# MoBA attention: layout of the decode score rows and synchronisation of the prompt heads' value pipeline

A Trainium2 kernel in raw Bass, reviewed for correctness before it was run.

## The reference

~~~python
import math
import jax, jax.numpy as jnp
from jax import lax
import numpy as np
D_MODEL = 2048
BATCH = 1
SEQ = 256
DEPTH = 1
DEC_BATCH = 8
DEC_SEQ = 1
PAST_LEN = 2048
PAGE_SIZE = 128
HEAD_DIM = 128
H_DN = 8
H_MOBA = 8
W_DN = H_DN * HEAD_DIM
W_MOBA = H_MOBA * HEAD_DIM
W_MIX = W_DN + W_MOBA
CONV_W = 4
CONV_CH = 3 * W_DN
DN_CHUNK = 64
MOBA_BLOCK = 256
MOBA_TOPK = 3
MOBA_Q_CHUNK = 16
N_BUCKETS = 32
MAX_DISTANCE = 128
N_MEM = 256
H_X = 4
W_X = H_X * HEAD_DIM
D_FF = -(-(8 * D_MODEL) // (3 * 256)) * 256
ALPHA = (2 * DEPTH) ** 0.25
BETA_INIT = (8 * DEPTH) ** -0.25
LN_EPS = 1e-5
RMS_EPS = 1e-6
L2_EPS = 1e-6
OFF_ZA = 3 * W_DN
OFF_BA = 4 * W_DN
OFF_AA = OFF_BA + H_DN
OFF_QB = OFF_AA + H_DN
OFF_KB = OFF_QB + W_MOBA
OFF_VB = OFF_KB + W_MOBA
W_IN_COLS = OFF_VB + W_MOBA
kernel_name = 'hybrid_gdn_moba_decoder_step'
def layer_norm(x, g, b):
    xf = x.astype(jnp.float32)
    mu = xf.mean(-1, keepdims=True)
    var = jnp.square(xf - mu).mean(-1, keepdims=True)
    return ((xf - mu) * lax.rsqrt(var + LN_EPS) * g.astype(jnp.float32) + b.astype(jnp.float32)).astype(x.dtype)
def post_norm(x, sub, g, b):
    return layer_norm(ALPHA * x + sub, g, b)
def l2norm(x):
    return x * lax.rsqrt(jnp.sum(x * x, -1, keepdims=True) + L2_EPS)
def short_conv(x_pad, w):
    T = x_pad.shape[1] - (CONV_W - 1)
    y = sum(w[j] * x_pad[:, j:j + T] for j in range(CONV_W))
    return jax.nn.silu(y)
def dn_prep(conv_out, ba, aa, a_log, dt_bias):
    B, T, _ = conv_out.shape
    c = conv_out.astype(jnp.float32)
    q = l2norm(c[..., :W_DN].reshape(B, T, H_DN, HEAD_DIM)) * HEAD_DIM ** -0.5
    k = l2norm(c[..., W_DN:2 * W_DN].reshape(B, T, H_DN, HEAD_DIM))
    v = c[..., 2 * W_DN:].reshape(B, T, H_DN, HEAD_DIM)
    beta = jax.nn.sigmoid(ba.astype(jnp.float32))
    g = -jnp.exp(a_log.astype(jnp.float32)) * jax.nn.softplus(
        aa.astype(jnp.float32) + dt_bias.astype(jnp.float32))
    return q, k, v, beta, g
def gated_delta_chunked(q, k, v, beta, g):
    B, T, H, D = q.shape
    C = DN_CHUNK
    NC = T // C
    def blk(x):
        return jnp.moveaxis(x.reshape((B, NC, C) + x.shape[2:]), 3, 1)
    q, k, v, beta, g = blk(q), blk(k), blk(v), blk(beta), blk(g)
    gc = jnp.cumsum(g, axis=-1)
    pos = jnp.arange(C)
    tri_incl = pos[:, None] >= pos[None, :]
    tri_strict = pos[:, None] > pos[None, :]
    decay = jnp.exp(jnp.where(tri_incl, gc[..., :, None] - gc[..., None, :], -jnp.inf))
    kbeta = k * beta[..., None]
    L = jnp.where(tri_strict, jnp.einsum('bhncd,bhned->bhnce', kbeta, k) * decay, 0.0)
    rhs = jnp.concatenate([v * beta[..., None], kbeta * jnp.exp(gc)[..., None]], -1)
    sol = lax.linalg.triangular_solve(L, rhs, left_side=True, lower=True, unit_diagonal=True)
    u0, kcum = sol[..., :D], sol[..., D:]
    qk = jnp.einsum('bhncd,bhned->bhnce', q, k) * decay
    q_dec = q * jnp.exp(gc)[..., None]
    k_dec = k * jnp.exp(gc[..., -1:] - gc)[..., None]
    g_last = jnp.exp(gc[..., -1])
    def step(S, xs):
        u0_c, kcum_c, qk_c, qd_c, kd_c, gl_c = xs
        u = u0_c - jnp.einsum('bhcd,bhde->bhce', kcum_c, S)
        o = jnp.einsum('bhcd,bhde->bhce', qd_c, S) + jnp.einsum('bhce,bhed->bhcd', qk_c, u)
        S = S * gl_c[..., None, None] + jnp.einsum('bhcd,bhce->bhde', kd_c, u)
        return S, o
    xs = (jnp.moveaxis(u0, 2, 0), jnp.moveaxis(kcum, 2, 0), jnp.moveaxis(qk, 2, 0),
          jnp.moveaxis(q_dec, 2, 0), jnp.moveaxis(k_dec, 2, 0), jnp.moveaxis(g_last, 2, 0))
    S0 = jnp.zeros((B, H, D, D), jnp.float32)
    S, o = lax.scan(step, S0, xs)
    o = jnp.transpose(o, (1, 0, 3, 2, 4)).reshape(B, T, H, D)
    return o, S
def gated_delta_recurrent(S, q, k, v, beta, g):
    def step(S, xs):
        q_t, k_t, v_t, b_t, g_t = xs
        S = S * jnp.exp(g_t)[..., None, None]
        u = b_t[..., None] * (v_t - jnp.einsum('bhde,bhd->bhe', S, k_t))
        S = S + jnp.einsum('bhd,bhe->bhde', k_t, u)
        o = jnp.einsum('bhde,bhd->bhe', S, q_t)
        return S, o
    xs = (jnp.moveaxis(q, 1, 0), jnp.moveaxis(k, 1, 0), jnp.moveaxis(v, 1, 0),
          jnp.moveaxis(beta, 1, 0), jnp.moveaxis(g, 1, 0))
    S, o = lax.scan(step, S, xs)
    return jnp.moveaxis(o, 0, 1), S
def gated_rmsnorm(o, z, w):
    B, T = o.shape[:2]
    o = o * lax.rsqrt(jnp.mean(o * o, -1, keepdims=True) + RMS_EPS) * w.astype(jnp.float32)
    return o.reshape(B, T, W_DN) * jax.nn.silu(z.astype(jnp.float32))
def t5_bucket(dist):
    d = jnp.maximum(dist, 0)
    max_exact = N_BUCKETS // 2
    ratio = jnp.log(jnp.maximum(d, max_exact).astype(jnp.float32) / max_exact) / math.log(MAX_DISTANCE / max_exact)
    large = jnp.minimum(max_exact + (ratio * (N_BUCKETS - max_exact)).astype(jnp.int32), N_BUCKETS - 1)
    return jnp.where(d < max_exact, d, large)
def moba_qkv(proj):
    B, T = proj.shape[:2]
    q = proj[..., OFF_QB:OFF_KB].reshape(B, T, H_MOBA, HEAD_DIM)
    k = proj[..., OFF_KB:OFF_VB].reshape(B, T, H_MOBA, HEAD_DIM)
    v = proj[..., OFF_VB:W_IN_COLS].reshape(B, T, H_MOBA, HEAD_DIM)
    return q, k, v
def moba_blocks(k, v):
    B, L, H, D = k.shape
    NB = -(-L // MOBA_BLOCK)
    pad = ((0, 0), (0, NB * MOBA_BLOCK - L), (0, 0), (0, 0))
    kb = jnp.pad(k, pad).reshape(B, NB, MOBA_BLOCK, H, D).transpose(0, 3, 1, 2, 4)
    vb = jnp.pad(v, pad).reshape(B, NB, MOBA_BLOCK, H, D).transpose(0, 3, 1, 2, 4)
    kmean = kb.astype(jnp.float32).mean(3)
    return kb, vb, kmean
def moba_attend(q, kb, vb, kmean, q_pos, rel_bias):
    B, Q, H, D = q.shape
    NB = kb.shape[2]
    K = min(MOBA_TOPK, NB)
    qf = q.astype(jnp.float32)
    own = q_pos // MOBA_BLOCK
    gate = jnp.einsum('bqhd,bhnd->bqhn', qf, kmean)
    past = jnp.arange(NB)[None, :] < own[:, None]
    gate = jnp.where(past[None, :, None, :], gate, -jnp.inf)
    top_s, top_i = lax.top_k(gate, K)
    sel_ok = jnp.isfinite(top_s)
    idx = jnp.concatenate([top_i, jnp.broadcast_to(own[None, :, None, None], (B, Q, H, 1))], -1)
    bi = jnp.arange(B)[:, None, None, None]
    hi = jnp.arange(H)[None, None, :, None]
    kg = kb[bi, hi, idx].astype(jnp.float32)
    vg = vb[bi, hi, idx].astype(jnp.float32)
    s = jnp.einsum('bqhd,bqhtkd->bqhtk', qf, kg) * HEAD_DIM ** -0.5
    kpos = idx[..., None] * MOBA_BLOCK + jnp.arange(MOBA_BLOCK)
    dist = q_pos[None, :, None, None, None] - kpos
    ok = jnp.concatenate([jnp.broadcast_to(sel_ok[..., None], (B, Q, H, K, MOBA_BLOCK)),
                          dist[..., K:, :] >= 0], axis=3)
    s = s + rel_bias.astype(jnp.float32)[t5_bucket(dist), jnp.arange(H)[None, None, :, None, None]]
    s = jnp.where(ok, s, -jnp.inf)
    p = jax.nn.softmax(s.reshape(B, Q, H, -1), axis=-1).reshape(s.shape)
    return jnp.einsum('bqhtk,bqhtkd->bqhd', p, vg)
def moba_prompt(q, kb, vb, kmean, rel_bias):
    B, S, H, D = q.shape
    qc = q.reshape(B, S // MOBA_Q_CHUNK, MOBA_Q_CHUNK, H, D).transpose(1, 0, 2, 3, 4)
    pos = jnp.arange(S, dtype=jnp.int32).reshape(-1, MOBA_Q_CHUNK)
    o = lax.map(lambda a: moba_attend(a[0], kb, vb, kmean, a[1], rel_bias), (qc, pos))
    return o.transpose(1, 0, 2, 3, 4).reshape(B, S, H, D)
def merge_groups(oa, ob, w_out_l, dtype):
    B, T = oa.shape[:2]
    o = jnp.concatenate([oa, ob.reshape(B, T, W_MOBA)], -1).astype(dtype)
    return o @ w_out_l
def prompt_mixer(x, w_in_l, conv_w, a_log, dt_bias, norm_w, w_out_l, rel_bias):
    proj = x @ w_in_l
    x_pad = jnp.pad(proj[..., :CONV_CH], ((0, 0), (CONV_W - 1, 0), (0, 0)))
    conv_state = x_pad[:, -(CONV_W - 1):]
    q, k, v, beta, g = dn_prep(short_conv(x_pad, conv_w), proj[..., OFF_BA:OFF_AA],
                               proj[..., OFF_AA:OFF_QB], a_log, dt_bias)
    oa, S_fin = gated_delta_chunked(q, k, v, beta, g)
    oa = gated_rmsnorm(oa, proj[..., OFF_ZA:OFF_BA], norm_w)
    qb, kb, vb = moba_qkv(proj)
    kbl, vbl, kmean = moba_blocks(kb, vb)
    ob = moba_prompt(qb, kbl, vbl, kmean, rel_bias)
    return merge_groups(oa, ob, w_out_l, x.dtype), kb, vb, S_fin, conv_state
def sample_mixer(x, k_pool, v_pool, page_table, S0, conv_state, w_in_l, conv_w, a_log, dt_bias,
                 norm_w, w_out_l, rel_bias):
    B, T, _ = x.shape
    proj = x @ w_in_l
    x_pad = jnp.concatenate([conv_state.astype(proj.dtype), proj[..., :CONV_CH]], 1)
    new_conv = x_pad[:, -(CONV_W - 1):]
    q, k, v, beta, g = dn_prep(short_conv(x_pad, conv_w), proj[..., OFF_BA:OFF_AA],
                               proj[..., OFF_AA:OFF_QB], a_log, dt_bias)
    oa, S_new = gated_delta_recurrent(S0.astype(jnp.float32), q, k, v, beta, g)
    oa = gated_rmsnorm(oa, proj[..., OFF_ZA:OFF_BA], norm_w)
    qb, kb, vb = moba_qkv(proj)
    past_k = k_pool[page_table].reshape(B, -1, H_MOBA, HEAD_DIM)
    past_v = v_pool[page_table].reshape(B, -1, H_MOBA, HEAD_DIM)
    past_len = past_k.shape[1]
    k_full = jnp.concatenate([past_k, kb.astype(past_k.dtype)], 1)
    v_full = jnp.concatenate([past_v, vb.astype(past_v.dtype)], 1)
    kbl, vbl, kmean = moba_blocks(k_full, v_full)
    q_pos = past_len + jnp.arange(T, dtype=jnp.int32)
    ob = moba_attend(qb, kbl, vbl, kmean, q_pos, rel_bias)
    return merge_groups(oa, ob, w_out_l, x.dtype), kb, vb, S_new, new_conv
def mem_kv(mem, w_kv):
    B = mem.shape[0]
    kv = mem @ w_kv
    return (kv[..., :W_X].reshape(B, N_MEM, H_X, HEAD_DIM),
            kv[..., W_X:].reshape(B, N_MEM, H_X, HEAD_DIM))
def cross_attend(h, mk, mv, w_q, w_o):
    B, T, _ = h.shape
    q = (h @ w_q).reshape(B, T, H_X, HEAD_DIM).astype(jnp.float32)
    s = jnp.einsum('bthd,bnhd->bhtn', q, mk.astype(jnp.float32)) * HEAD_DIM ** -0.5
    p = jax.nn.softmax(s, axis=-1)
    o = jnp.einsum('bhtn,bnhd->bthd', p, mv.astype(jnp.float32)).reshape(B, T, W_X).astype(h.dtype)
    return o @ w_o
def swiglu(h, w1, w2):
    gu = h @ w1
    return (jax.nn.silu(gu[..., :D_FF]) * gu[..., D_FF:]) @ w2
def setup_inputs(seed: int = 0) -> dict:
    key = jax.random.key(seed)
    ks = jax.random.split(key, 24)
    f32 = jnp.float32
    n_pages = PAST_LEN // PAGE_SIZE
    n_used = DEC_BATCH * n_pages
    n_pool = n_used + max(1, n_used // 4)
    def nrm(k, shape, scale=1.0):
        return scale * jax.random.normal(k, shape, f32)
    page_table = jax.random.permutation(ks[6], n_pool)[:n_used].reshape(DEC_BATCH, n_pages).astype(jnp.int32)
    dt = jnp.exp(jax.random.uniform(ks[10], (DEPTH, H_DN), f32, math.log(1e-3), math.log(1e-1)))
    return {
        'x_prompt': nrm(ks[0], (BATCH, SEQ, D_MODEL)),
        'x_sample': nrm(ks[1], (DEC_BATCH, DEC_SEQ, D_MODEL)),
        'cache_k': nrm(ks[2], (DEPTH, n_pool, PAGE_SIZE, H_MOBA, HEAD_DIM)),
        'cache_v': nrm(ks[3], (DEPTH, n_pool, PAGE_SIZE, H_MOBA, HEAD_DIM)),
        'cache_mem_k': nrm(ks[4], (DEPTH, DEC_BATCH, N_MEM, H_X, HEAD_DIM)),
        'cache_mem_v': nrm(ks[5], (DEPTH, DEC_BATCH, N_MEM, H_X, HEAD_DIM)),
        'state_dn': nrm(ks[7], (DEPTH, DEC_BATCH, H_DN, HEAD_DIM, HEAD_DIM), 0.1),
        'state_conv': nrm(ks[8], (DEPTH, DEC_BATCH, CONV_W - 1, CONV_CH)),
        'page_table': page_table,
        'mem_prompt': nrm(ks[9], (BATCH, N_MEM, D_MODEL)),
        'w_in': nrm(ks[11], (DEPTH, D_MODEL, W_IN_COLS), D_MODEL ** -0.5),
        'dn_conv_w': nrm(ks[12], (DEPTH, CONV_W, CONV_CH), CONV_W ** -0.5),
        'dn_a_log': jnp.log(jax.random.uniform(ks[13], (DEPTH, H_DN), f32, 1.0, 16.0)),
        'dn_dt_bias': dt + jnp.log(-jnp.expm1(-dt)),
        'dn_norm_w': 1.0 + nrm(ks[14], (DEPTH, HEAD_DIM), 0.1),
        'w_out': nrm(ks[15], (DEPTH, W_MIX, D_MODEL), W_MIX ** -0.5 * BETA_INIT),
        'rel_bias': nrm(ks[16], (N_BUCKETS, H_MOBA), 0.2),
        'x_wq': nrm(ks[17], (DEPTH, D_MODEL, W_X), D_MODEL ** -0.5),
        'x_wkv': nrm(ks[18], (DEPTH, D_MODEL, 2 * W_X), D_MODEL ** -0.5),
        'x_wo': nrm(ks[19], (DEPTH, W_X, D_MODEL), W_X ** -0.5 * BETA_INIT),
        'ffn_w1': nrm(ks[20], (DEPTH, D_MODEL, 2 * D_FF), D_MODEL ** -0.5),
        'ffn_w2': nrm(ks[21], (DEPTH, D_FF, D_MODEL), D_FF ** -0.5 * BETA_INIT),
        'ln_g': 1.0 + nrm(ks[22], (DEPTH, 3, D_MODEL), 0.05),
        'ln_b': nrm(ks[23], (DEPTH, 3, D_MODEL), 0.02),
    }
def reference(x_prompt, x_sample, cache_k, cache_v, cache_mem_k, cache_mem_v, state_dn, state_conv,
              page_table, mem_prompt, w_in, dn_conv_w, dn_a_log, dn_dt_bias, dn_norm_w, w_out, rel_bias,
              x_wq, x_wkv, x_wo, ffn_w1, ffn_w2, ln_g, ln_b):
    xp, xs = x_prompt, x_sample
    kp_l, vp_l, ks_l, vs_l, mkp_l, mvp_l, sp_l, ss_l, cp_l, cs_l = [], [], [], [], [], [], [], [], [], []
    for l in range(DEPTH):
        mix_p, kp, vp, sp, cp = prompt_mixer(xp, w_in[l], dn_conv_w[l], dn_a_log[l], dn_dt_bias[l],
                                             dn_norm_w[l], w_out[l], rel_bias)
        mix_s, k_s, v_s, s_s, c_s = sample_mixer(xs, cache_k[l], cache_v[l], page_table, state_dn[l],
                                                 state_conv[l], w_in[l], dn_conv_w[l], dn_a_log[l],
                                                 dn_dt_bias[l], dn_norm_w[l], w_out[l], rel_bias)
        xp = post_norm(xp, mix_p, ln_g[l, 0], ln_b[l, 0])
        xs = post_norm(xs, mix_s, ln_g[l, 0], ln_b[l, 0])
        mkp, mvp = mem_kv(mem_prompt, x_wkv[l])
        xp = post_norm(xp, cross_attend(xp, mkp, mvp, x_wq[l], x_wo[l]), ln_g[l, 1], ln_b[l, 1])
        xs = post_norm(xs, cross_attend(xs, cache_mem_k[l], cache_mem_v[l], x_wq[l], x_wo[l]),
                       ln_g[l, 1], ln_b[l, 1])
        xp = post_norm(xp, swiglu(xp, ffn_w1[l], ffn_w2[l]), ln_g[l, 2], ln_b[l, 2])
        xs = post_norm(xs, swiglu(xs, ffn_w1[l], ffn_w2[l]), ln_g[l, 2], ln_b[l, 2])
        kp_l.append(kp); vp_l.append(vp); ks_l.append(k_s); vs_l.append(v_s)
        mkp_l.append(mkp); mvp_l.append(mvp)
        sp_l.append(sp.astype(x_prompt.dtype)); ss_l.append(s_s.astype(state_dn.dtype))
        cp_l.append(cp); cs_l.append(c_s)
    return (xp, xs, jnp.stack(kp_l), jnp.stack(vp_l), jnp.stack(ks_l), jnp.stack(vs_l),
            jnp.stack(mkp_l), jnp.stack(mvp_l), jnp.stack(sp_l), jnp.stack(ss_l),
            jnp.stack(cp_l), jnp.stack(cs_l))
_drawn_inputs = setup_inputs
def setup_inputs(seed=0):
    import zlib
    import numpy as np
    out = dict(_drawn_inputs(seed))
    spreads = {}
    factors = {'cache_k': 2.869, 'cache_v': 2.725, 'rel_bias': 4.353, 'dn_norm_w': 2.701}
    for name, (base, spread) in spreads.items():
        noise = np.random.default_rng([zlib.crc32(name.encode()), seed]).standard_normal(out[name].shape)
        drawn = base * np.exp(spread * noise) if base else spread * noise
        out[name] = __import__('jax').numpy.asarray(drawn.astype(out[name].dtype))
    for name, factor in factors.items():
        out[name] = (out[name] * factor).astype(out[name].dtype)
    return out
~~~

## The kernel before

This version passed the check below.

Parts that the change does not touch are left out, as marked.

~~~python
from contextlib import ExitStack
import math
import numpy as np
import concourse.bass as bass
from concourse import mybir
F32 = mybir.dt.float32
F32R = mybir.dt.float32r
I32 = mybir.dt.int32
U32 = mybir.dt.uint32
ACT = mybir.ActivationFunctionType
ALU = mybir.AluOpType
AXX = mybir.AxisListType.X
ds = bass.ds
P = 128
D_MODEL = 2048
KC = D_MODEL // P
SEQ = 256
NSAMP = 8
T = SEQ + NSAMP
H = 8
HX = 4
N_MEM = 256
PAST = 2048
PAGE = 128
PAGES = PAST // PAGE
BLOCKS = PAST // 256
TOPK = 3
D_FF = 5632
CONV_W = 4
W_IN_COLS = 7184
ALPHA = 2.0 ** 0.25
SCALE = P ** -0.5
LN_EPS, RMS_EPS, L2_EPS = 1e-5, 1e-6, 1e-6
NEG = -1e30
LEVELS = 7
SMALL = 5
CONV_ROWS = NSAMP * (CONV_W - 1) * 24
PARTS = 4
K_RING = 8
OHW = 384
_C = {}
# ... lines 42 to 47 left out
C_COLS = _at
# ... lines 49 to 95 left out
def build(nc, a, o):
    ctx = ExitStack()
    with ctx:
        def sb(name, shape, dt=F32, stack=ctx):
            return stack.enter_context(nc.sbuf_tensor(name, shape, dt))
        def sem(name):
            return ctx.enter_context(nc.semaphore(name))
        def steps(name, names, start=0):
            return Steps(sem(name), names, start)
        gr_scratch = nc.dram_tensor("gr_scratch", (H, OHW), F32).ap()
        u_scratch = nc.dram_tensor("u_scratch", (NSAMP, H, P), F32).ap()
        C = sb("C", [P, C_COLS])
# ... lines 108 to 134 left out
        sbeta = sb("sbeta", [P, NSAMP, H], stack=mix)
        brow = sb("brow", [64, 130], stack=mix)
        ptab_i = sb("ptab_i", [64, PAGES], I32, mix)
        ptab = sb("ptab", [64, PAGES], stack=mix)
# ... lines 139 to 141 left out
        picked = sb("picked", [64, TOPK, BLOCKS], stack=mix)
        sraw = sb("sraw", [P, PAST], stack=mix)
        pj_flat = pj[:].rearrange("p a n -> p (a n)")
        x_in = pj_flat[:, 0:KC * T].rearrange("p (k n) -> p k n", k=KC)
# ... lines 146 to 207 left out
        LEVELS_AT = _C["levels"][0]
# ... lines 209 to 215 left out
        V_SLOT = 8 * P
        ATT = 4 * V_SLOT
# ... lines 218 to 228 left out
        v_rooms = [(pj_flat, 8 * T), (pj_flat, 16 * T)] + [(kring_flat, i * V_SLOT) for i in range(4)]
        v_rooms += [(sraw, 0), (sraw, V_SLOT), (z_flat, 0)]
        v_pages = [span(x, at_, V_SLOT) for x, at_ in v_rooms]
        v_index = span(C, _C["onehot_p"][0], 48).bitcast(U32)
# ... lines 233 to 237 left out
        HALF = 4 * P
# ... lines 239 to 289 left out
        psum_g = ctx.enter_context(nc.psum_tensor("psum_g", [P, 2, 512], F32))
        M = ctx.enter_context(nc.psum_tensor("M", [P, 6, 512], F32))
# ... lines 292 to 302 left out
        s_act = steps("s_act", [f"{n}{g}" for g in range(PARTS) for n in ("hx", "hw", "hv")] + ["h2", "abt", "beta", "exp", "ln1", "ea", "ngc", "eg", "dtot", "kdec",
            "sdec", "sbeta", "beta2", "ghc", "ptab", "gr", "brow"])
        s_dve = steps("s_dve", [f"{n}{g}" for g in range(PARTS) for n in ("lx", "lw", "lv")] + ["l2", "sel1", "sel2", "sel", "ab", "y", "mn", "sp", "g", "gsp", "bsp", "tot", "bdec",
            "cv0", "cv1", "cv1a", "cv2", "cv2a"])
# ... lines 307 to 312 left out
        a_pool = steps("a_pool", ["edge"])
        n_act, n_pe, n_dve = (steps(f"n_{e}", names) for e, names in (("act", ["sq", "log", "rsq"]), ("pe", ["sum"]),
                                                                    ("dve", ["q", "k"])))
        se_act = steps("se_act", ["rows0"])
        se_dve = steps("se_dve", ["rows1", "gate", "best", "best_i", "best_f", "picked", "pick", "page_f", "wide"])
        d_ptab = sem("d_ptab")
# ... lines 319 to 332 left out
        e_out = sem("e_out")
        c_pe = steps("c_pe", ["tv", "sc", "tp", "oo"])
        c_act = steps("c_act", ["tv", "e", "tp"])
        c_dve = steps("c_dve", ["big", "mx", "rc", "pr", "oo"])
        z_act, z_dve = (steps(f"z_{e}", [name]) for e, name in (("act", "z"), ("dve", "oz")))
        slope_in = [sem(f"slope_in{s}") for s in range(2)]
# ... lines 339 to 358 left out
        SUMS, SQUARES = (0, 16, 16, 32), (0, 16, 16, 32)
        q4 = range(4)
        LN_PARTS = [slice(0, 2), slice(2, 4), slice(4, 8), slice(8, 12), slice(12, 14), slice(14, 16)]
        NG = len(LN_PARTS)
        ROUND = (0, None, 1)
# ... lines 364 to 380 left out
        STAGES = {}
# ... lines 382 to 386 left out
        UNITS = 4 * (STAGES["a"][1] + STAGES["b"][1])
        KEY_UNITS = 4 * STAGES["a"][1]
        PAIR_FIRST, PAIR_SPAN = 11, 8
        A_, B_, C_, D_ = 2, 3, 4, 5
# ... lines 391 to 399 left out
        BURST_UNITS = sorted([u for u in range(KEY_UNITS) if u not in (5, 9)] + [18, 26])
# ... lines 401 to 419 left out
        FIRST_HEAD = KEY_UNITS + 3
        FIRST_Z = KEY_UNITS + 8
# ... lines 422 to 483 left out
        KTAIL = 56 - 24
        def k_slot(m):
            r = m % K_RING
            if r < K_RING - 2:
                return kring[:, r].rearrange("p h t -> p (h t)")
            return sraw[:, (r - (K_RING - 2)) * H * P:(r - (K_RING - 3)) * H * P]
        XH, XL = (lambda k: xh[:, k]), (lambda k: xl[:, k])
        WIDE, FIRST_WIDE = T + 8, 5
        wide_h, wide_l = (x[:].rearrange("p k n -> p (k n)")[:, KC * T - (KC - FIRST_WIDE) * WIDE:KC * T]
                          .rearrange("p (k n) -> p k n", n=WIDE) for x in (xh, xl))
        RH = lambda k: rx[:, 0, k, 0:T + 2] if k < FIRST_WIDE else wide_h[:, k - FIRST_WIDE, 0:T + 2]
        RL = lambda k: rx[:, 1, k, 0:T + 2] if k < FIRST_WIDE else wide_l[:, k - FIRST_WIDE, 0:T + 2]
        RAW_UNITS = 8
        BANKS = [M[:, 2], M[:, 3], M[:, 4], M[:, 5], psum_g[:, 0], psum_g[:, 1], M[:, 2], M[:, 3]]
# ... lines 498 to 501 left out
        GROUPS = [("w1a", "w2a", 0, 16), ("w1b", "w2b", 16, 16), ("w1c", "w2c", 32, 12)]
        E_OUT = 16 * 3
        END = STAGES["w2c"][0] + STAGES["w2c"][1]
# ... lines 505 to 736 left out
        def _(act):
# ... lines 738 to 800 left out
            nc.scalar.copy(gr, M[0:8, 3, 0:OHW]).then_inc(s_act.sem, 1)
            nc.scalar.copy(brow[:], M[0:64, 0, 0:130]).then_inc(s_act.sem, 1)
            wait(act, s_act, "gr")
            act.dma_start(gr_scratch, gr).then_inc(gr_done, 16)
# ... lines 805 to 862 left out
            def second_chunk(p):
                wait(act, b_pe, "u1", p)
                nc.scalar.copy(uu_c[:, 1], halves(C_)).then_inc(b_act.sem, 1)
            def outputs(p):
                wait(act, b_pe, "o", p)
                nc.scalar.activation(flat4(at0), M[:, A_], ACT.Square).then_inc(b_act.sem, 1)
                nc.scalar.copy(flat4(oc), M[:, A_]).then_inc(b_act.sem, 1)
            def output_norms(p):
                if p == 3:
                    act.preload_act_table_set("natural_log_exp_and_others")
                wait(act, b_pe, "rms", p)
                nc.scalar.activation(flat4(t1), M[:, C_], ACT.Ln, bias=RMS_EPS, scale=1.0 / P).then_inc(b_act.sem, 1)
                wait(act, b_act, "log", p)
                nc.scalar.activation(flat4(t1), flat4(t1), ACT.Exp, scale=-0.5).then_inc(b_act.sem, 1)
            def value_rows(j):
                wait(act, c_pe, "tv", j)
                nc.scalar.copy(vk_rows.rearrange("p w n -> p (w n)"), M[:, D_, 0:256]).then_inc(c_act.sem, 1)
            def exps(j):
                wait(act, c_dve, "mx", j)
                nc.scalar.activation(att_p[:, 0:P], att_p[:, 0:P], ACT.Exp, bias=astat[:, 0, 0:1], accum_out=astat[:, 1, 0:1])
                nc.scalar.activation(att_p[:, P:3 * P], att_p[:, P:3 * P], ACT.Exp, bias=astat[:, 0, 1:2],
                                     accum_out=astat[:, 1, 1:2]).then_inc(c_act.sem, 1)
            def turned(j):
                wait(act, c_pe, "tp", j)
                nc.scalar.copy(att_pt.rearrange("p w n -> p (w n)"), M[:, 1, 0:384]).then_inc(c_act.sem, 1)
            def page_rows(b):
                act.wait_ge(v_used, 2 * b + 2)
                if b:
                    wait(act, w_pe, "fold", b - 1)
                if b == 1:
                    nc.scalar.copy(pown.rearrange("p b h -> p (b h)"), M[:, 0, 320:384])
                nc.scalar.copy(v_rows.rearrange("p s n -> p (s n)"), M[:, 0, 0:256]).then_inc(w_act.sem, 1)
            def load_slope(j):
                act.dma_start(slope[:, j % 2], bass.AP(gr_scratch.tensor, j * OHW + 1, [[1, P], [1, SEQ]])).then_inc(slope_in[j % 2], 16)
            for u in range(UNITS):
                if u == UNITS - 2:
                    wait(act, g_dve, "so")
                    nc.scalar.activation(f_tmp[:, 0], so, ACT.Square).then_inc(f_act.sem, 1)
                p, r = pair_at(u)
                j = u - FIRST_HEAD
                i = u // 4 - 1
                b = u - KEY_UNITS - 5
                rows_first = FIRST_Z < u and j - 1 < H
                if rows_first:
                    page_rows(b)
                    turned(j - 1)
                if (p, r) == (3, 0):
                    decays(p)
                upper(act, turn, u + 1)
                if 0 <= i < n and u % 4 == 1:
                    convolved(i)
                elif 0 <= i < n and u % 4 == 2:
                    norms(i)
                if 0 <= b < NSAMP and not rows_first:
                    page_rows(b)
                if u == KEY_UNITS:
                    act.wait_ge(k_used, K_RING + NSAMP * PAGES)
                    nc.scalar.copy(sraw[0:64, 0:1024].rearrange("p (g n) -> p g n", g=2), M[0:64, 0:2]).then_inc(se_act.sem, 1)
                    load_slope(0)
                    load_slope(1)
                elif u == KEY_UNITS + 1:
                    wait(act, a_act, "silu_s", n - 1)
                    nc.scalar.activation(smp_rs, smp[:, 0:16], ACT.Square).then_inc(n_act.sem, 1)
                elif u == KEY_UNITS + 2:
                    wait(act, n_pe, "sum")
                    nc.scalar.activation(smp_rs.rearrange("p c b -> p (c b)"), M[:, 1, 0:P], ACT.Ln, bias=L2_EPS).then_inc(n_act.sem, 1)
                    wait(act, n_act, "log")
                    nc.scalar.activation(smp_rs, smp_rs, ACT.Exp, scale=-0.5).then_inc(n_act.sem, 1)
                if 0 <= j - 1 < H and not rows_first:
                    turned(j - 1)
                if r == 0 and p < 3:
                    decays(p)
                elif r == 5:
                    first_chunk(p)
                    first_state(p)
                elif r == 6:
                    outputs(p)
                elif r == 7:
                    output_norms(p)
                if 0 <= j < H:
                    value_rows(j)
                if u == KEY_UNITS + 3:
                    wait(act, e_pe, "pt")
                    wait(act, e_pool, "zp")
                    for g in range(4):
                        nc.scalar.copy(weight_part(0, g), page_weights(0, g))
                    exps(0)
                    load_slope(2)
                    for g in range(4):
                        last = nc.scalar.copy(weight_part(1, g), page_weights(1, g))
                    last.then_inc(e_act.sem, 1)
                if u in (UNITS - 4, UNITS - 3):
                    s = u - (UNITS - 4)
                    wait(act, g_dve, "clear")
                    wait(act, g_pe, f"rows{s}")
                    for g in range(2):
                        ins = nc.scalar.copy(u_rows[32 * g:32 * g + 16, s], M[32 * g:32 * g + 16, 2 + s, 0:P])
                    ins.then_inc(g_act.sem, 1)
                if u == UNITS - 2:
                    act.preload_act_table_set("natural_log_exp_and_others")
                    wait(act, f_pe, "rms")
                    nc.scalar.activation(f_tmp[:, 1].rearrange("p h b -> p (h b)"), M[:, 4, 256:320], ACT.Ln, bias=RMS_EPS,
                                         scale=1.0 / P).then_inc(f_act.sem, 1)
                    wait(act, f_act, "log")
                    nc.scalar.activation(f_tmp[:, 1], f_tmp[:, 1], ACT.Exp, scale=-0.5).then_inc(f_act.sem, 1)
                    act.preload_act_table(ACT.Silu)
                elif u == UNITS - 1:
                    wait(act, w_dve, "out")
                    for g in range(2):
                        wait(act, f_pe, f"read{2 + g}")
                        nc.scalar.copy(xh[:, 8 + 4 * g:12 + 4 * g], qb[:, 4 * g:4 * g + 4]).then_inc(f_act.sem, 1)
                    wait(act, z_dve, "oz", 3)
                    wait(act, f_dve, "oz0")
                    wait(act, f_pe, "read0")
                    nc.scalar.copy(xh[:, 0:4], pj[:, 0:4]).then_inc(f_act.sem, 1)
# ... lines 978 to 1163 left out
        def _(dve):
# ... lines 1165 to 1319 left out
                        vec(nc.vector.tensor_tensor(t1c, yc, by_block(beta), ALU.mult))
                        wait(dve, b_dve, "t1_0", p)
                        vec(nc.vector.tensor_tensor(xc, over(constant(SMALL)), t1c, ALU.subtract))
                        wait(dve, b_dve, "x_0", p)
                        vec(nc.vector.transpose(flat4(yc), flat4(xc)))
                    elif not xy:
                        wait(dve, b_pe, f"t1_{l}", p)
                        vec(nc.vector.tensor_tensor(t1c, small(A_), by_block(beta), ALU.mult))
                    elif 0 < l < SMALL - 1:
                        wait(dve, b_pe, f"xt_{l}", p)
                        wait(dve, b_dve, f"x_{l - 1}", p)
                        vec(nc.vector.tensor_tensor(xc, xc, small(B_), ALU.subtract))
                        wait(dve, b_dve, f"x_{l}", p)
                        vec(nc.vector.transpose(flat4(yc), flat4(xc)))
                    elif l:
                        wait(dve, b_pe, f"xt_{l}", p)
                        wait(dve, b_dve, f"x_{l - 1}", p)
                        if p == 0:
                            wait(dve, b_clear, "clear")
                        high = slice(64, P)
                        nc.vector.tensor_tensor(xc[high], xc[high], small(B_, high), ALU.subtract)
                        for q in range(2):
                            vec(nc.vector.tensor_tensor(quarter(xlo, q), xc[part(q)], small(B_, part(q)), ALU.subtract))
                        wait(dve, b_dve, "xq", p)
                        for q in (2, 3, 0, 1):
                            ins = nc.vector.transpose(quarter(yi, q), quarter(xlo, q) if q < 2 else xc[part(q)])
                        vec(ins)
                elif s == 15:
                    wait(dve, b_pe, "t1_5", p)
                    vec(nc.vector.tensor_tensor(t1c, small(A_), by_block(beta), ALU.mult))
                elif s == 16:
                    wait(dve, b_pe, "xt_5", p)
                    vec(nc.vector.tensor_scalar(quarter(xlo, 1, 0), small(B_, part(1)), -1.0, None, ALU.mult))
                    for q in (0, 2):
                        ins = nc.vector.tensor_scalar(quarter(yi, q, q + 1), small(B_, part(q)), -1.0, None, ALU.mult)
                    vec(ins)
                elif s == 17:
                    wait(dve, b_pe, "t1_6", p)
                    high = slice(64, P)
                    vec(nc.vector.tensor_tensor(t6[high], small(A_, high, 64), by_block(beta, 64, high), ALU.mult))
                elif s == 18:
                    wait(dve, b_pe, "xt_6", p)
                    vec(nc.vector.tensor_scalar(yi[0:64, :, 64:P], small(B_, slice(0, 64), 64), -1.0, None, ALU.mult))
                elif s == 23:
                    wait(dve, b_act, "s1", p)
                    vec(nc.vector.tensor_tensor(sf, s1, second(dtot), ALU.mult))
                elif s == 25:
                    wait(dve, b_pe, "s2", p)
                    wait(dve, b_dve, "sdec", p)
                    vec(nc.vector.tensor_tensor(sf, sf, halves(B_, 1), ALU.add))
                elif s == 28:
                    wait(dve, b_act, "rsq", p)
                    vec(nc.vector.scalar_tensor_tensor(pj[:, 2 * p:2 * p + 2, 0:SEQ], oc.rearrange("p (h c) n -> p h (c n)", c=2),
                                                       norm_w[:, 0:1], t1.rearrange("p (h c) n -> p h (c n)", c=2), ALU.mult,
                                                       ALU.mult))
            def score_rows():
                dve.wait_ge(k_used, K_RING + NSAMP * PAGES)
                nc.vector.tensor_copy(sraw[0:64, 1024:2048].rearrange("p (g n) -> p g n", g=2), M[64:128, 0:2])\
                  .then_inc(se_dve.sem, 1)
            def pick_blocks():
                wait(dve, se_act, "rows0")
                wait(dve, se_dve, "rows1")
                nc.vector.tensor_reduce(gate, sraw[0:64].rearrange("p (n t) -> p n t", n=BLOCKS), AXX, ALU.add).then_inc(se_dve.sem, 1)
                wait(dve, se_dve, "gate")
                nc.vector.max(best, gate).then_inc(se_dve.sem, 1)
                wait(dve, se_dve, "best")
                nc.vector.max_index(best_i, best, gate).then_inc(se_dve.sem, 1)
                wait(dve, se_dve, "best_i")
                nc.vector.tensor_copy(best_f, best_i).then_inc(se_dve.sem, 1)
                wait(dve, se_dve, "best_f")
                nc.vector.tensor_tensor(picked[:], best_f[:, 0:TOPK].unsqueeze(2).to_broadcast([64, TOPK, BLOCKS]),
                                        const("iota", 64).unsqueeze(1).to_broadcast([64, TOPK, BLOCKS]),
                                        ALU.is_equal).then_inc(se_dve.sem, 1)
            def pick_pages():
                wait(dve, se_dve, "picked")
                wait(dve, s_act, "ptab")
                for half in range(2):
                    last = nc.vector.tensor_tensor(
                        pick_page[:, :, half], picked[:],
                        ptab[:].rearrange("p (n s) -> p s n", s=2)[:, half:half + 1].to_broadcast([64, TOPK, BLOCKS]), ALU.mult)
                last.then_inc(se_dve.sem, 1)
                wait(dve, se_dve, "pick")
                nc.vector.tensor_reduce(page_f[:, 0:6], pick_page.rearrange("p j s n -> p (j s) n"), AXX,
                                        ALU.add).then_inc(se_dve.sem, 1)
                wait(dve, se_dve, "page_f")
                nc.vector.scalar_tensor_tensor(wide.rearrange("p (s q) -> p s q", s=6),
                                               page_f[:, 0:6].unsqueeze(2).to_broadcast([64, 6, 16]), 16.0 * H,
                                               const("v_row", 64).unsqueeze(1).to_broadcast([64, 6, 16]), ALU.mult,
                                               ALU.add).then_inc(se_dve.sem, 1)
            def sample_scales():
                wait(dve, n_act, "rsq")
                nc.vector.scalar_tensor_tensor(smp[:, 0:8], smp[:, 0:8], SCALE, smp_rs[:, 0:8], ALU.mult,
                                               ALU.mult).then_inc(n_dve.sem, 1)
                nc.vector.tensor_tensor(smp[:, 8:16], smp[:, 8:16], smp_rs[:, 8:16], ALU.mult).then_inc(n_dve.sem, 1)
            def own_products():
                dve.wait_ge(psum_free, 4 * turn + KEY_UNITS + 2)
                nc.vector.tensor_tensor(prod.rearrange("p b h -> p h b"), qb[:, :, SEQ:T], kv[:, 0:8, SEQ:T],
                                        ALU.mult).then_inc(e_dve.sem, 1)
            def last_page():
                nc.vector.scalar_tensor_tensor(sraw[0:64, 15 * P:], sraw[0:64, 15 * P:], brow[:, 128:129], brow[:, 0:P],
                                               ALU.subtract, ALU.add).then_inc(e_dve.sem, 1)
                wait(dve, e_dve, "last")
            by_turn = probs[:, 0:256 * TOPK].rearrange("p (e m) -> p e m", e=8)
            def gather_blocks(first, last):
                for n_ in range(first, last):
                    block_n = sraw[0:64, 256 * n_:256 * (n_ + 1)].rearrange("p (n e) -> p e n", e=8)
                    if n_:
                        wait(dve, e_dve, f"c{n_ - 1}")
                    for j in range(TOPK):
                        dst = by_turn[:, :, 32 * j:32 * (j + 1)]
                        if n_ == 0:
                            ins = nc.vector.tensor_scalar(dst, block_n, picked[:, j, 0:1], None, ALU.mult)
                        else:
                            ins = nc.vector.scalar_tensor_tensor(dst, block_n, picked[:, j, n_:n_ + 1], dst, ALU.mult, ALU.add)
                    ins.then_inc(e_dve.sem, 1)
            def largest():
                wait(dve, e_pe, "own")
                nc.vector.scalar_tensor_tensor(probs[:, 768:769], M[0:64, 0, 448:449], brow[:, 128:129], brow[:, 129:130],
                                               ALU.subtract, ALU.add).then_inc(e_dve.sem, 1)
                wait(dve, e_dve, "own")
                nc.vector.tensor_reduce(pstat[:, 0:1], probs, AXX, ALU.max, negate=True).then_inc(e_dve.sem, 1)
            def probabilities():
                wait(dve, e_act, "exp")
                nc.vector.reciprocal(pstat[:, 2:3], pstat[:, 1:2]).then_inc(e_dve.sem, 1)
                wait(dve, e_dve, "rsum")
                nc.vector.tensor_scalar(probs, probs, pstat[:, 2:3], None, ALU.mult).then_inc(e_dve.sem, 1)
                wait(dve, e_dve, "norm")
                nc.vector.tensor_scalar(own_diag, ident[0:64, 0:64], probs[:, 768:769], None, ALU.mult).then_inc(e_dve.sem, 1)
            def spread():
                wait(dve, e_pe, "pt")
                wait(dve, e_pool, "zp")
                for g in range(4):
                    last = nc.vector.tensor_copy(weight_part(2, g), page_weights(2, g))
                last.then_inc(v_weights, 1)
            def scores_max(j):
                wait(dve, c_pe, "sc", j)
                dve.wait_ge(slope_in[j % 2], 16 * (j // 2 + 1))
                for t in range(2):
                    part = slice(P * t, P * t + P * (t + 1))
                    last = nc.vector.tensor_tensor_reduce(att_p[:, part], M[:, 1, part], slope[:, j % 2, 0:P * (t + 1)][:, ::-1], 1.0, NEG,
                                                          ALU.add, ALU.max, astat[:, 0, t:t + 1])
                last.then_inc(c_dve.sem, 1)
                wait(dve, c_dve, "big", j)
                nc.vector.tensor_scalar(astat[:, 0], astat[:, 0], -1.0, None, ALU.mult).then_inc(c_dve.sem, 1)
            def scores_norm(j):
                wait(dve, c_act, "e", j)
                nc.vector.reciprocal(astat[:, 2], astat[:, 1]).then_inc(c_dve.sem, 1)
                wait(dve, c_dve, "rc", j)
                nc.vector.tensor_scalar(att_p[:, 0:P], att_p[:, 0:P], astat[:, 2, 0:1], None, ALU.mult)
                nc.vector.tensor_scalar(att_p[:, P:3 * P], att_p[:, P:3 * P], astat[:, 2, 1:2], None, ALU.mult).then_inc(c_dve.sem, 1)
            def head_out(j):
                wait(dve, c_pe, "oo", j)
                nc.vector.tensor_copy(qb[:, j, 0:SEQ], M[:, D_, 256:512]).then_inc(c_dve.sem, 1)
            def gated(j):
                wait(dve, z_act, "z", j)
                wait(dve, b_dve, "ow", j // 2)
                nc.vector.tensor_tensor(pj[:, j, 0:SEQ], pj[:, j, 0:SEQ], zt[:, j % 2], ALU.mult).then_inc(z_dve.sem, 1)
            s_q, s_k, s_v = (smp[:, 8 * s:8 * s + 8].rearrange("p h b -> p b h") for s in range(3))
            def sample_products():
                wait(dve, n_dve, "k")
                nc.vector.tensor_tensor(dsm[:, 0], s_q, s_k, ALU.mult).then_inc(g_dve.sem, 1)
            def sample_delta():
                kq = M[:, 4, 0:64].rearrange("p (b h) -> p b h", b=NSAMP)
# ... lines 1483 to 1928 left out
        def _(pe):
# ... lines 1930 to 2045 left out
                        small(B_, yc, t1c)
                elif s == 15:
                    wait(pe, b_dve, "x_4", p)
                    for w in range(4):
                        at = slice(32 * w, 32 * w + 32)
                        nc.tensor.matmul(M[32:64, A_, at], at0[0:32, w, 32:64], xlo[0:32, w, 0:32], start=True, stop=True)
                        last = nc.tensor.matmul(M[96:P, A_, at], at0[64:96, w, 96:P], xc[64:96, w], start=True, stop=True)
                    last.then_inc(b_pe.sem, 1)
                elif s == 16:
                    wait(pe, b_dve, "t1_5", p)
                    wait(pe, b_dve, "y_5", p)
                    for w in range(4):
                        at = slice(32 * w, 32 * w + 32)
                        low = yi[32:64, w, 32:64]
                        nc.tensor.matmul(M[32:64, B_, at], low, t1c[32:64, w], start=True, stop=True)
                        nc.tensor.matmul(M[0:32, B_, at], t1c[32:64, w], low, start=True, stop=True)
                        last = nc.tensor.matmul(M[64:96, B_, at], t1c[96:P, w], yi[96:P, w, 96:P], start=True, stop=True)
                    last.then_inc(b_pe.sem, 1)
                elif s == 17:
                    wait(pe, b_dve, "x_5", p)
                    for w in range(4):
                        last = nc.tensor.matmul(M[64:P, A_, 64 * w:64 * w + 64], at0[0:64, w, 64:P], xlo[0:64, w], start=True, stop=True)
                    last.then_inc(b_pe.sem, 1)
                elif s == 18:
                    wait(pe, b_dve, "t1_6", p)
                    wait(pe, b_dve, "y_6", p)
                    for w in range(4):
                        last = nc.tensor.matmul(M[0:64, B_, 64 * w:64 * w + 64], t6[64:P, w], yi[64:P, w, 64:P], start=True, stop=True)
                    last.then_inc(b_pe.sem, 1)
                elif s == 19:
                    wait(pe, b_dve, "y_end", p)
                    each(lambda h: col(A_, h), lambda h: rk[:, h], lambda h: yi[:, 2 * h + 1], range(2))
                    each(lambda h: col(A_, h, 256), lambda h: yi[:, 2 * h], lambda h: vb[:, 2 * h], range(2))
                elif s == 21:
                    wait(pe, b_act, "u0", p)
                    each(lambda h: col(B_, h), lambda h: kd[:, 2 * h], lambda h: uu[:, 2 * h], range(2))
                elif s == 23:
                    wait(pe, b_act, "s1", p)
                    for h in range(2):
                        nc.tensor.matmul(col(C_, h), yi[:, 2 * h + 1], vb[:, 2 * h + 1], start=True, stop=False)
                        last = nc.tensor.matmul(col(C_, h), kcn[:, h], s1[:, h], start=False, stop=True)
                    last.then_inc(b_pe.sem, 1)
                elif s == 25:
                    wait(pe, b_act, "u1", p)
                    each(lambda h: col(B_, h, 256), lambda h: kd[:, 2 * h + 1], lambda h: uu[:, 2 * h + 1], range(2))
                    for h in range(2):
                        nc.tensor.matmul(col(A_, 2 * h), uu[:, 2 * h], qkd[:, 2 * h], start=True, stop=True)
                        nc.tensor.matmul(col(A_, 2 * h + 1), uu[:, 2 * h + 1], qkd[:, 2 * h + 1], start=True, stop=False)
                        last = nc.tensor.matmul(col(A_, 2 * h + 1), s1[:, h], qd[:, h], start=False, stop=True)
                    last.then_inc(b_pe.sem, 1)
                elif s == 27:
                    wait(pe, b_act, "sq", p)
                    nc.tensor.matmul(M[:, C_], ones, flat4(at0), start=True, stop=True).then_inc(b_pe.sem, 1)
            def value_turn(j):
                pe.wait_ge(psum_free, 4 * turn + KEY_UNITS + j + 3)
                if j == 0:
                    wait(pe, a_act, "log", 7)
                else:
                    wait(pe, c_dve, "oo", j - 1)
                for t in range(2):
                    last = nc.tensor.transpose(M[:, D_, t * P:(t + 1) * P], kv[:, H + j, t * P:(t + 1) * P], ident)
                last.then_inc(c_pe.sem, 1)
            def head_scores(j):
                if j == 0:
                    wait(pe, n_act, "log")
                for t in range(2):
                    out = M[:, 1, P * t:P * t + P * (t + 1)]
                    last = nc.tensor.matmul(out, qb[:, j, t * P:(t + 1) * P], kv[:, j, 0:P * (t + 1)], start=True, stop=True)
                last.then_inc(c_pe.sem, 1)
            def head_turn(j):
                wait(pe, c_dve, "pr", j)
                for w in range(3):
                    last = nc.tensor.transpose(M[:, 1, w * P:(w + 1) * P], att_p[:, w * P:(w + 1) * P], ident)
                last.then_inc(c_pe.sem, 1)
            def head_values(j):
                wait(pe, c_act, "tp", j)
                nc.tensor.matmul(M[:, D_, 256:256 + P], vk_rows[:, 0], att_pt[:, 0], start=True, stop=True)
                nc.tensor.matmul(M[:, D_, 256 + P:512], vk_rows[:, 0], att_pt[:, 1], start=True, stop=False)
                nc.tensor.matmul(M[:, D_, 256 + P:512], vk_rows[:, 1], att_pt[:, 2], start=False, stop=True).then_inc(c_pe.sem, 1)
            def page_values(group, between=lambda: None):
                if group == 0:
                    pe.wait_ge(v_weights, 1)
                    wait(pe, e_act, "pt")
                pe.wait_ge(v_full[group % 3], 48 * (group // 3 + 1))
                for d in range(TOPK):
                    for e_ in range(8):
                        if (d, e_) == (1, 4):
                            between()
                        rows = 32 * (e_ % 4)
                        last = nc.tensor.matmul(M[rows:rows + 4, 0, (group % 2) * P:(group % 2 + 1) * P],
                                                weights[d][:, group, e_], v_pages[3 * (group % 3) + d][:, e_ * P:(e_ + 1) * P],
                                                start=(d == 0 and e_ < 4), stop=(d == TOPK - 1 and e_ >= 4),
                                                skip_group_check=True)
                last.then_inc(v_used, 1)
            def state_rows(s):
                pe.wait_ge(d_state[s], 16 * 8)
                if s == 0:
                    wait(pe, g_dve, "keep")
                for h in range(H):
                    for g in range(4):
                        b = 4 * s + g
                        nc.tensor.matmul(M[32 * g:32 * g + 16, 2 + s, 0:P], zk[:, b, h], state_half(b, h // 4)[:, h % 4],
                                         start=(h == 0), stop=False, skip_group_check=True)
                for g in range(4):
                    last = nc.tensor.matmul(M[32 * g:32 * g + 16, 2 + s, 0:P], vz[:, 4 * s + g], ident, start=False, stop=True,
                                            skip_group_check=True)
                last.then_inc(g_pe.sem, 1)
            def tiles_at(u, place):
                steps = steps_at(u, place)
                return steps if steps and 7 <= steps[0] <= 18 else ()
            def beside(u, k):
                j = u - FIRST_HEAD
                p, r = pair_at(u)
                if k % 4 == 3 and not tiles_at(u, k // 4):
                    for s in steps_at(u, k // 4):
                        delta(p, s)
                if k == (8 if j == 1 else 3) and 0 <= j - 1 < H:
                    head_turn(j - 1)
                elif k == (11 if j == 1 else 6) and 0 <= j - 1 < H:
                    head_values(j - 1)
                if k == 1:
                    if u == KEY_UNITS + 1:
                        wait(pe, se_act, "rows0")
                        wait(pe, se_dve, "wide")
                        for d in range(TOPK):
                            for g in range(4):
                                last = nc.tensor.matmul(M[32 * g:32 * g + 32, 0, 16 * d:16 * d + 16], wide[:, 32 * d:32 * d + 32],
                                                        ident[0:64, g:64:4], start=True, stop=True)
                        last.then_inc(e_pe.sem, 1)
                    elif u == KEY_UNITS + 2:
                        wait(pe, n_act, "sq")
                        nc.tensor.matmul(M[:, 1, 0:P], ones, smp_rs.rearrange("p c b -> p (c b)"), start=True,
                                         stop=True).then_inc(n_pe.sem, 1)
                elif k == 5:
# ... lines 2180 to 2286 left out
            MH, ML = (lambda k: mem_h[:, k]), (lambda k: mem_l[:, k])
# ... lines 2288 to 2397 left out
            for s1_, s2_, first, nk in GROUPS:
# ... lines 2399 to 2409 left out
                GH, GL = (lambda k: gh[:, k]), (lambda k: gl[:, k])
# ... lines 2411 to 2418 left out
_PLAIN = ["state_conv", "page_table", "dn_a_log",
          "dn_dt_bias", "dn_norm_w", "rel_bias"]
_OUT = [("y", (P, KC, T)), ("kv", (P, 2 * H, T)), ("mem_k", (P, HX, N_MEM)), ("mem_v", (P, 2, HX * P)),
# ... lines 2422 to 2466 left out
def kernel(**inputs):
# ... lines 2468 to 2471 left out
    for name, x in arrays.items():
        a[name] = nc.dram_tensor(name, x.shape, mybir.dt.from_np(x.dtype), kind="ExternalInput").ap()
    o = {name: nc.dram_tensor("out_" + name, shape, F32, kind="ExternalOutput").ap() for name, shape in _OUT}
# ... lines 2475 to 2478 left out
~~~

## The change

The decode scores are permuted within each 256-token block while they leave PSUM, so that every later gather reads contiguous runs of 32 instead of stepping by 8. `last_page` and `gather_blocks` index the new order. In the prompt heads, PE may turn the next head's values without first waiting for DVE to drain the previous head's output. The wait for that drain moves to `head_values`, whose matmuls overwrite the drained columns.

~~~diff
--- before.py
+++ after.py
@@ -916,9 +916,10 @@
                 if 0 <= b < NSAMP and not rows_first:
                     page_rows(b)
                 if u == KEY_UNITS:
                     act.wait_ge(k_used, K_RING + NSAMP * PAGES)
-                    nc.scalar.copy(sraw[0:64, 0:1024].rearrange("p (g n) -> p g n", g=2), M[0:64, 0:2]).then_inc(se_act.sem, 1)
+                    nc.scalar.copy(sraw[0:64, 0:1024].rearrange("p (n e m) -> p n m e", n=4, e=8),
+                                   M[0:64, 0:2].rearrange("p g (b m e) -> p (g b) m e", b=2, e=8)).then_inc(se_act.sem, 1)
                     load_slope(0)
                     load_slope(1)
                 elif u == KEY_UNITS + 1:
                     wait(act, a_act, "silu_s", n - 1)
@@ -1373,9 +1374,10 @@
                                                        norm_w[:, 0:1], t1.rearrange("p (h c) n -> p h (c n)", c=2), ALU.mult,
                                                        ALU.mult))
             def score_rows():
                 dve.wait_ge(k_used, K_RING + NSAMP * PAGES)
-                nc.vector.tensor_copy(sraw[0:64, 1024:2048].rearrange("p (g n) -> p g n", g=2), M[64:128, 0:2])\
+                nc.vector.tensor_copy(sraw[0:64, 1024:2048].rearrange("p (n e m) -> p n m e", n=4, e=8),
+                                      M[64:128, 0:2].rearrange("p g (b m e) -> p (g b) m e", b=2, e=8))\
                   .then_inc(se_dve.sem, 1)
             def pick_blocks():
                 wait(dve, se_act, "rows0")
                 wait(dve, se_dve, "rows1")
@@ -1415,15 +1417,16 @@
                 dve.wait_ge(psum_free, 4 * turn + KEY_UNITS + 2)
                 nc.vector.tensor_tensor(prod.rearrange("p b h -> p h b"), qb[:, :, SEQ:T], kv[:, 0:8, SEQ:T],
                                         ALU.mult).then_inc(e_dve.sem, 1)
             def last_page():
-                nc.vector.scalar_tensor_tensor(sraw[0:64, 15 * P:], sraw[0:64, 15 * P:], brow[:, 128:129], brow[:, 0:P],
+                page = sraw[0:64, 14 * P:].rearrange("p (e m) -> p e m", e=8)[:, :, 16:32]
+                nc.vector.scalar_tensor_tensor(page, page, brow[:, 128:129], brow[:, 0:P].rearrange("p (m e) -> p e m", e=8),
                                                ALU.subtract, ALU.add).then_inc(e_dve.sem, 1)
                 wait(dve, e_dve, "last")
             by_turn = probs[:, 0:256 * TOPK].rearrange("p (e m) -> p e m", e=8)
             def gather_blocks(first, last):
                 for n_ in range(first, last):
-                    block_n = sraw[0:64, 256 * n_:256 * (n_ + 1)].rearrange("p (n e) -> p e n", e=8)
+                    block_n = sraw[0:64, 256 * n_:256 * (n_ + 1)].rearrange("p (e m) -> p e m", e=8)
                     if n_:
                         wait(dve, e_dve, f"c{n_ - 1}")
                     for j in range(TOPK):
                         dst = by_turn[:, :, 32 * j:32 * (j + 1)]
@@ -2099,10 +2102,8 @@
             def value_turn(j):
                 pe.wait_ge(psum_free, 4 * turn + KEY_UNITS + j + 3)
                 if j == 0:
                     wait(pe, a_act, "log", 7)
-                else:
-                    wait(pe, c_dve, "oo", j - 1)
                 for t in range(2):
                     last = nc.tensor.transpose(M[:, D_, t * P:(t + 1) * P], kv[:, H + j, t * P:(t + 1) * P], ident)
                 last.then_inc(c_pe.sem, 1)
             def head_scores(j):
@@ -2118,8 +2119,10 @@
                     last = nc.tensor.transpose(M[:, 1, w * P:(w + 1) * P], att_p[:, w * P:(w + 1) * P], ident)
                 last.then_inc(c_pe.sem, 1)
             def head_values(j):
                 wait(pe, c_act, "tp", j)
+                if j:
+                    wait(pe, c_dve, "oo", j - 1)
                 nc.tensor.matmul(M[:, D_, 256:256 + P], vk_rows[:, 0], att_pt[:, 0], start=True, stop=True)
                 nc.tensor.matmul(M[:, D_, 256 + P:512], vk_rows[:, 0], att_pt[:, 1], start=True, stop=False)
                 nc.tensor.matmul(M[:, D_, 256 + P:512], vk_rows[:, 1], att_pt[:, 2], start=False, stop=True).then_inc(c_pe.sem, 1)
             def page_values(group, between=lambda: None):
~~~

## The check

The check is the build for the chip, then a run in the instruction-level simulator with its race detector on. The run must end, and the outputs must be finite and agree with the reference within bounds. The ways it can end:

A. it passes
B. a data race: two accesses to the same memory (SBUF, PSUM or DRAM) that nothing orders, a PSUM bank conflict among them
C. a semaphore race: a wait that different increments can meet, or an increment or clear that is not ordered with a wait and can change what the wait sees
D. deadlock or hang: instructions wait on each other for ever, whether the build finds the cycle, the simulator stops, or the run times out
E. NaN or inf turns up in an output or on the way
F. wrong values: finite, but they differ from the reference by more than the check allows
G. a read of memory that was never written or still holds another tile's data, or an access out of bounds
H. the build refuses the kernel: no space, an operand or instruction that the hardware rules do not allow, or a check of the builder such as low-precision accumulation
I. the chip stops the program with an error

## The review, before the run

**Score layout.** Token t = 8m + e of block n now sits at 256n + 32e + m.
- The ACT destination `"p (n e m) -> p n m e"` has shape 4×32×8 with steps 256, 1, 32. The source `"p g (b m e) -> p (g b) m e"` has steps 256, 8, 1, and g merges with b because 512 = 2·256. Element order agrees, with three free dimensions on each side.
- DVE does the same for blocks 4–7 from partitions 64–127. The engines still read different quadrants and write disjoint halves of `sraw`.
- In `last_page`, 14·P = 1792 is the start of block 7. `[:, :, 16:32]` selects m ≥ 16, which is tokens 128–255. `brow` viewed as `"p (m e) -> p e m"` gives 8×16 in the same order, and the in-place update is elementwise.
- In `gather_blocks`, the old `(n e) -> e n` view and the new `(e m)` view yield the same logical 8×32 block, so `by_turn` is unchanged.
- `pick_blocks` sums each block in another order. Only fp32 rounding moves, so a changed top-3 would need a near tie.
- Blocks keep their byte ranges, so the waits that protect reuse of `sraw` as a K slot or V room still cover them. All columns are written before the reduce, through `rows0` and `rows1`.

**Semaphore counts.** No increment was added or removed.
- `c_pe` still advances tv, sc, tp, oo per head, and `c_dve` advances big, mx, rc, pr, oo.
- The moved wait cannot deadlock. `head_turn(j)` already waits for `pr` of j, count 5j+4, which lies beyond `oo` of j−1, count 5j. For the same reason it adds no ordering in its new place.

**Bank D_ (M bank 5), the least trusted place.**
- `value_turn(j)`: PE writes columns 0:256.
- `value_rows(j)`: ACT reads 0:256.
- `head_values(j)`: PE writes 256:512.
- `head_out(j)`: DVE reads 256:512 with `nc.vector.tensor_copy(qb[:, j, 0:SEQ], M[:, D_, 256:512])`.

The ACT pair is safe. `head_values(j-1)` waits for `c_act` tp of j−1, which follows tv of j−1.

The DVE pair was ordered by `wait(pe, c_dve, "oo", j - 1)` at the top of `value_turn`. That line is gone. PE finishes `head_values(j-1)`, signals `oo`, and may then start `value_turn(j)` while DVE copies 256:512 out. The columns are disjoint, but both accesses cover all 128 partitions of one 2 KiB bank. The Trainium skill's "PSUM — Partial Sum Buffer" says a TensorE write and a VectorE read of one bank and quadrant collide even at disjoint columns, and it calls for ordering by bank.

Could another wait order the two?
- `psum_free` at 4·turn + KEY_UNITS + j + 3 tracks projection evacuation. It need not follow `head_out(j-1)`, which itself waits on PE work inside the same unit.
- `c_act` tp of j−1 precedes `head_values(j-1)`, so it precedes the read.
- `pr` of j comes after `value_turn(j)` and is too late.
- Delta steps that wait on `b_dve` could order some heads by chance. With heads on units KEY_UNITS+3+j, the last ones appear to run beside the final pair's late steps. There, PE steps 25 and 27 wait only on `b_act` (`u1`, `sq`), and PE shows no step 28. For those heads no visible PE wait on DVE lies between `head_values(j-1)` and `value_turn(j)`.

The rest of the code respects banks: the score copies split by quadrant, and `page_rows` waits for `fold`. The removed wait looks like the guard for this bank. The remaining doubt is a hidden ordering in the omitted PE schedule.

**Other points.** `vk_rows` reuse is safe because tv of j follows oo of j−1 on PE. The accumulation in 384:512 still begins with `start=True`, after the transposes. No new memory is read before it is written.

Chances: A 25%, B 66%, C 1%, D 1%, E 1%, F 3%, G 1%, H 2%, I 0%.

Forecast: B

## The result

The version failed with a data race.

~~~text
PsumBankConflict: PSUM bank conflict (core 0): DVE READ(M) and the earlier PE WRITE(M) both use PSUM bank 7, partitions 0-31, and nothing orders them: the earlier instruction is PE instruction #3862 and engine DVE is only synchronized with PE instructions through #3854. Two engines may not access one 2048-byte PSUM bank within the same 32-partition quadrant at the same time, reads included and whether or not their bytes overlap (here partitions 0-127 on PE and 0-127 on DVE): the bank is one single-ported RAM per partition and the hardware does not arbitrate. On trn2 the NEFF runs to completion and NRT reports TRAINIUM_NC_ERROR_TYPE_PSUM_COLLISION (NRT_EXEC_COMPLETED_WITH_ERR, code 1004), a colliding read can return corrupted data and a colliding Activation or DVE write is mostly dropped; measured for every pairing of a PE write, an Activation read or write and a DVE read or write in one block, clean across quadrants and across banks. Order the two with a semaphore wait, or put them on different banks. (neuron-cc's scheduler fences such pairs, in a pass concourse does not run; Tile serializes the accesses to each PSUM bank.)
Prior Instruction I-11103 :  PE Matmult out=[dt.float32@M_set+2688:[[3072, 128], [1, 128]]] in=[dt.float32@C_set:[[2078, 128], [1, 128]], dt.float32@kv_set+2504:[[4224, 128], [1, 128]]] start_tensor_calc=True stop_tensor_calc=True is_transpose=True tile_size=(128, 128) tile_position=(0, 0)  update:S[c_pe]++1
Current Instruction I-5224 : DVE TensorCopy wait:S[c_pe]>=4 out=[dt.float32@qb_set:[[2112, 128], [1, 256]]] in=[dt.float32@M_set+2816:[[3072, 128], [1, 256]]]  update:S[c_dve]++1
~~~

## The repair

A later version passed the same check. Against the failing version:

~~~diff
--- before.py
+++ after.py
@@ -2097,37 +2097,37 @@
                         last = nc.tensor.matmul(col(A_, 2 * h + 1), s1[:, h], qd[:, h], start=False, stop=True)
                     last.then_inc(b_pe.sem, 1)
                 elif s == 27:
                     wait(pe, b_act, "sq", p)
                     nc.tensor.matmul(M[:, C_], ones, flat4(at0), start=True, stop=True).then_inc(b_pe.sem, 1)
             def value_turn(j):
                 pe.wait_ge(psum_free, 4 * turn + KEY_UNITS + j + 3)
                 if j == 0:
                     wait(pe, a_act, "log", 7)
+                else:
+                    wait(pe, c_dve, "oo", j - 1)
                 for t in range(2):
                     last = nc.tensor.transpose(M[:, D_, t * P:(t + 1) * P], kv[:, H + j, t * P:(t + 1) * P], ident)
                 last.then_inc(c_pe.sem, 1)
             def head_scores(j):
                 if j == 0:
                     wait(pe, n_act, "log")
                 for t in range(2):
                     out = M[:, 1, P * t:P * t + P * (t + 1)]
                     last = nc.tensor.matmul(out, qb[:, j, t * P:(t + 1) * P], kv[:, j, 0:P * (t + 1)], start=True, stop=True)
                 last.then_inc(c_pe.sem, 1)
             def head_turn(j):
                 wait(pe, c_dve, "pr", j)
                 for w in range(3):
                     last = nc.tensor.transpose(M[:, 1, w * P:(w + 1) * P], att_p[:, w * P:(w + 1) * P], ident)
                 last.then_inc(c_pe.sem, 1)
             def head_values(j):
                 wait(pe, c_act, "tp", j)
-                if j:
-                    wait(pe, c_dve, "oo", j - 1)
                 nc.tensor.matmul(M[:, D_, 256:256 + P], vk_rows[:, 0], att_pt[:, 0], start=True, stop=True)
                 nc.tensor.matmul(M[:, D_, 256 + P:512], vk_rows[:, 0], att_pt[:, 1], start=True, stop=False)
                 nc.tensor.matmul(M[:, D_, 256 + P:512], vk_rows[:, 1], att_pt[:, 2], start=False, stop=True).then_inc(c_pe.sem, 1)
             def page_values(group, between=lambda: None):
                 if group == 0:
                     pe.wait_ge(v_weights, 1)
                     wait(pe, e_act, "pt")
                 pe.wait_ge(v_full[group % 3], 48 * (group // 3 + 1))
                 for d in range(TOPK):
~~~

## Which parts matter

Each of these was run through the same check:

- only the part of the repair at lines 2106 to 2106 (from `for t in range(2):`) of the failing version: passed the check
- only the part of the repair at lines 2123 to 2124 (from `if j:`) of the failing version: failed with a data race, as before

## Why

The fault is the removal of two lines from `value_turn`: `else:` and `wait(pe, c_dve, "oo", j - 1)`. They held PE back from bank `D_` until DVE had finished `head_out(j - 1)`.

The addresses in the message name the pair.
- A row of `M` is 6 × 512 = 3072 elements and `D_` is 5, so the bank starts at 2560.
- The PE output at `M_set+2688` is 2560 + 128, the second transpose of `value_turn` (t = 1).
- Its input `kv_set+2504` is 9 × 264 + 128, with T = 264. So H + j = 9 and j = 1.
- The DVE copy reads `M_set+2816`, which is 2560 + 256, and writes the start of `qb`. That is `head_out(0)`.
- Its wait `S[c_pe]>=4` is the "oo" of head 0, since `c_pe` counts tv, sc, tp, oo.
- `psum_g` has two banks. If they are banks 0 and 1, `M[:, 5]` is the reported bank 7.

In PE order, `head_values(0)` raises `c_pe` to 4 and `value_turn(1)` follows. The value 4 releases the DVE copy. It does not hold PE, whose visible wait in `value_turn(1)` is now only `psum_free`. The report shows that this count does not order the pair.

The copy of columns 256:512 and the transposes into 0:256 may therefore run in either order or together. The tool met the PE write first and found DVE synchronised with PE only through #3854, while the transpose is #3862. The bytes are disjoint, but the bank and all four quadrants are shared.

Moving the wait to `head_values` is aimed at the columns that those matmuls overwrite, but the conflict is over the bank. The wait comes too late, after the transposes of the same head. It is also redundant there: `head_turn(j)` already waits for `pr` of j, count 5j + 4 of `c_dve`, while `oo` of j − 1 is count 5j.

The run of parts decides the rest. The part at line 2106, which puts the `else` wait back before the transposes, passes alone, with the later wait still present. The part at lines 2123–2124, which only deletes the wait from `head_values`, fails as before. So the restored wait is the repair and the deletion is tidying.

The restored wait is a real cure. The copy in `head_out(j - 1)` itself carries the increment, and PE issues the transposes only after that count has arrived. The wait orders the two accesses and does not merely silence the check.

The score layout is not involved. The edits to the ACT and DVE score copies, `last_page` and `gather_blocks` all remain in the version that passed.

The evidence does not settle three things. The report covers the pair of heads 0 and 1, so it does not show which later pairs were also unordered. It does not show that the two accesses overlapped in time, only that nothing ordered them. Moving the transposes to another bank instead of waiting is not run.

## On a chip

It can do harm on a chip: if the two accesses overlap, the run can end with status 1004 and the DVE copy of a head's output can return wrong data, although the columns are disjoint. This rests on the tool message and on the Trainium skill's "PSUM — Partial Sum Buffer", which reports such collisions as measured on trn2; whether the timing would make them overlap in this kernel is not run.

## The review in hindsight

The forecast was right, and so was the place. The deciding step was to list the prompt heads' four users of bank `D_` and ask what still ordered `head_out(j-1)` against `value_turn(j)`, judging by bank and quadrant rather than by columns. The review also compared count 5j + 4 with 5j and concluded that the moved wait "adds no ordering in its new place", which fits the two part runs.

The report names another pair than the one the review leaned on, which does not make that step wrong. The review allowed that delta steps "could order some heads by chance" and rested its case on the last heads, beside the final pair's late steps. The reported pair is heads 0 and 1, the first possible one. Printed code pointed to that pair as a tight one: `k == (11 if j == 1 else 6)` puts `head_values(0)` later in its unit than the other heads' calls. The exact distance to `value_turn(1)` depends on omitted lines, so the review could not have proved this pair from what was printed.

## What to carry to other kernels

When a wait is moved later because the columns it protects are only overwritten later, check every access between the old and the new place against the whole 2 KiB PSUM bank and its quadrants. A PE write and a DVE read at disjoint columns of one bank still need an order where they share a quadrant. Compare the moved wait's count with the waits already passed on that engine: if an earlier wait needs a higher count of the same semaphore, with no clear or decrement in between, the new place adds nothing, and any ordering that the old place gave and the kernel needs has to come from somewhere else.
